# A change to a kernel

A Trainium2 kernel in Tile. Each change is traced through the code before it is run; then its result is given, and at the end why.

## The inputs

From the reference program:

~~~python
D_MODEL = 1024
BATCH = 1
SEQ = 256
DEPTH = 2
HEAD_DIM = 64
A_HEADS = 6
A_WIDTH = A_HEADS * HEAD_DIM
B_Q_HEADS = 6
B_KV_HEADS = 2
B_WIDTH = B_Q_HEADS * HEAD_DIM
B_KV_WIDTH = B_KV_HEADS * HEAD_DIM
C_HEADS = 4
C_WIDTH = C_HEADS * HEAD_DIM
D_MIX = A_WIDTH + B_WIDTH + C_WIDTH
IN_SPLITS = (3 * A_WIDTH, A_WIDTH, 2 * A_HEADS, 2 * A_HEADS,
             B_WIDTH, B_KV_WIDTH, B_KV_WIDTH,
             2 * C_WIDTH, C_WIDTH, C_WIDTH, C_WIDTH)
D_IN = sum(IN_SPLITS)
CONV_K = 5
GDN_CHUNK = 64
HGRN_CHUNK = 64
Q_BLOCK = 128
GRID_W = 64
ROPE_AXIS_DIM = HEAD_DIM // 2
ROPE_THETA = 10000.0
MEM_TOKENS = 256
X_HEADS = 4
X_HEAD_DIM = D_MODEL // X_HEADS
D_FF = 2816
N_EXPERTS = 8
TOP_K = 2
D_FF_EXPERT = 3584
MOE_BLOCK = 128
N_DENSE = (DEPTH + 1) // 2
N_MOE = DEPTH // 2
DN_ALPHA = (2 * DEPTH) ** 0.25
DN_BETA = (8 * DEPTH) ** -0.25
LN_EPS = 1e-5
RMS_EPS = 1e-6
kernel_name = 'hybrid_parallel_heads_deepnorm_encoder'
~~~

The reference program's inputs, by name, type and shape:

~~~text
x: float32 [1, 256, 1024]
mem: float32 [1, 256, 1024]
w_in: float32 [2, 1024, 3480]
conv_w: float32 [2, 5, 1152]
gdn_a_log: float32 [2, 2, 6]
gdn_dt_bias: float32 [2, 2, 6]
gdn_norm_w: float32 [2, 64]
q_norm_w: float32 [2, 64]
k_norm_w: float32 [2, 64]
hgrn_lb_logits: float32 [2, 256]
hgrn_norm_w: float32 [2, 64]
w_out: float32 [2, 1024, 1024]
ln1_g: float32 [2, 1024]
ln1_b: float32 [2, 1024]
xq: float32 [2, 1024, 1024]
xk: float32 [2, 1024, 1024]
xv: float32 [2, 1024, 1024]
xo: float32 [2, 1024, 1024]
ln2_g: float32 [2, 1024]
ln2_b: float32 [2, 1024]
ffn_wg: float32 [1, 1024, 2816]
ffn_wu: float32 [1, 1024, 2816]
ffn_wd: float32 [1, 2816, 1024]
moe_router: float32 [1, 1024, 8]
moe_wg: float32 [1, 8, 1024, 3584]
moe_wu: float32 [1, 8, 1024, 3584]
moe_wd: float32 [1, 8, 3584, 1024]
ln3_g: float32 [2, 1024]
ln3_b: float32 [2, 1024]
~~~

## The kernel

This version passes the check below. Parts that the changes do not touch are left out, as marked.

~~~python
import math
from contextlib import ExitStack, contextmanager
import numpy as np
import concourse.bass as bass
import concourse.tile as tile
from concourse import mybir
from concourse._compat import with_exitstack
F32 = mybir.dt.float32
F32R = mybir.dt.float32r
I32 = mybir.dt.int32
U32 = mybir.dt.uint32
AF = mybir.ActivationFunctionType
OP = mybir.AluOpType
AX = mybir.AxisListType
PSUM = bass.MemoryType.PSUM
P = 128
D = 1024
KT = D // P
S = 256
NH = S // P
L = 2
HD = 64
AH, AW = 6, 384
CH, CW = 4, 256
D_IN = 3480
D_FF = 2816
NE = 8
FE = 3584
XH = 4
ALPHA = (2 * L) ** 0.25
LN_EPS = 1e-5
RMS_EPS = 1e-6
NRAW = 5
LEVELS = (16, 8, 4, 2, 1)
def _constants():
# ... lines 36 to 39 left out
    parts = {}
# ... lines 41 to 47 left out
    parts["iotas"] = np.concatenate([np.tile(p[None, :], (P, 1)), np.tile(NE - np.arange(NE)[None, :], (P, 1))], 1)
# ... lines 49 to 52 left out
    hm, pm = [], []
# ... lines 54 to 75 left out
    ang = np.stack([(tok // 64).astype(np.float32)[:, None] * inv,
                    (tok % 64).astype(np.float32)[:, None] * inv], 1).astype(np.float64)
    cos, sin = np.cos(ang), np.sin(ang)
    ct = np.stack([cos, cos], 2).reshape(NH, P, 64).transpose(1, 0, 2)
    st = np.stack([-sin, sin], 2).reshape(NH, P, 64).transpose(1, 0, 2)
    parts["cos"], parts["sin"] = ct, st
    cols, where = [], {}
    at = 0
    for k, v in parts.items():
        v = np.asarray(v, np.float32).reshape(P, -1)
        where[k] = (at, v.shape[1])
        at += v.shape[1]
        cols.append(v)
    return np.concatenate(cols, 1), where
def _vec(a, n, **k):
    return a
@with_exitstack
def tile_encoder(ctx: ExitStack, tc: tile.TileContext, a: dict, out: bass.AP, cw: dict, dbg=None, stop=None):
    nc = tc.nc
    V, A, G, T, SY = nc.vector, nc.scalar, nc.gpsimd, nc.tensor, nc.sync
    R_ = lambda ap: ap.bitcast(F32)
    def D_(name, ap):
        if dbg is not None and name in dbg:
            SY.dma_start(dbg[name], ap)
    con = ctx.enter_context(tc.tile_pool(name="con", bufs=1))
    act = ctx.enter_context(tc.tile_pool(name="act", bufs=1))
    psa = ctx.enter_context(tc.tile_pool(name="psa", bufs=4, space=PSUM))
    psb = ctx.enter_context(tc.tile_pool(name="psb", bufs=4, space=PSUM))
    A.preload_act_table_set("natural_log_exp_and_others")
    def bank(pool, tag, name, dt=F32):
        return pool.tile([P, 512], dt, name=name, tag=tag)
    def small(name, shape):
        n, w = cw[name]
        t = con.tile([P, w], F32, name="c_" + name)
        A.dma_start(t, a["consts"][:, n:n + w])
        return t
    ident = small("ident", None)
    strict = small("strict", None).rearrange("p (d j) -> p d j", d=2)
    incl = small("incl", None).rearrange("p (d j) -> p d j", d=2)
    tri = small("tri", None).rearrange("p (d j) -> p d j", d=2)
    blk64 = small("blk64", None)
    before = small("before", None)
    iotas = small("iotas", None)
    i32 = small("i32", None)
    sl32 = small("sl32", None).rearrange("p (d j) -> p d j", d=2)
    pm = small("pm", None).rearrange("p (l j) -> p l j", l=6)
    cost = small("cos", None).rearrange("p (h j) -> p h j", h=2)
    sint = small("sin", None).rearrange("p (h j) -> p h j", h=2)
    n0, w0 = cw["hm"]
    n1, w1 = cw["strict32"]
    hm = con.tile([P, w0 + w1], F32R, name="hm")
    with tc.tile_pool(name="tmp0", bufs=1) as tmp0:
        hmr = tmp0.tile([P, w0 + w1], F32, name="hmr")
        A.dma_start(hmr, a["consts"][:, n0:n0 + w0 + w1])
        V.tensor_copy(hm, hmr)
    strict32 = hm[:, w0:].rearrange("p (d j) -> p d j", d=2)
    hm = hm[:, :w0].rearrange("p (d l j) -> p d l j", d=2, l=6)
    ones = con.tile([P, P], F32, name="ones")
    G.memset(ones, 1.0)
    kc = con.tile([P, 4], F32, name="kc")
# ... lines 136 to 138 left out
    G.memset(kc[:, 3:4], LN_EPS)
    eps_b, l8_b, z_b, lne_b = (kc[:, i:i + 1] for i in range(4))
    rows = con.tile([P, L, 280], F32, name="rows")
    A.dma_start(rows, a["rows"][None].to_broadcast([P, L, 280]))
    cwt = con.tile([P, L, 9, 5], F32, name="cwt")
    A.dma_start(cwt, a["conv"].rearrange("l p f k -> p l f k"))
    rth = con.tile([P, KT, NE], F32R, name="rth")
    rtl = con.tile([P, KT, NE], F32R, name="rtl")
    nega = con.tile([P, L, 12], F32, name="nega")
    lb = con.tile([P, 2, CW], F32, name="lb")
    A.activation(nega, rows[:, :, 0:12], AF.Exp)
    V.tensor_scalar(nega, nega, -1.0, None, op0=OP.mult)
    with tc.tile_pool(name="tmp1", bufs=1) as tmp1:
        rt = tmp1.tile([P, KT, NE], F32, name="rt")
        A.dma_start(rt, a["moe_router"][0].rearrange("(k p) e -> p k e", p=P))
        V.tensor_copy(rth, rt)
        V.tensor_sub(rtl, rt, R_(rth))
        lbt = tmp1.tile([P, 2, CW], F32, name="lbt")
        A.dma_start(lbt, a["lbl"][None].to_broadcast([P, 2, CW]))
        V.tensor_max(lb[:, 0], lbt[:, 0], lbt[:, 1])
        V.tensor_sub(lbt[:, 0], lbt[:, 0], lb[:, 0])
        V.tensor_sub(lbt[:, 1], lbt[:, 1], lb[:, 0])
        A.activation(lbt, lbt, AF.Exp)
        V.tensor_add(lb[:, 0], lbt[:, 0], lbt[:, 1])
        V.reciprocal(lb[:, 1], lb[:, 0])
        V.tensor_mul(lb[:, 0], lbt[:, 1], lb[:, 1])
        V.tensor_scalar(lb[:, 1], lb[:, 0], -1.0, 1.0, op0=OP.mult, op1=OP.add)
    x = act.tile([P, NH, D], F32, name="x")
    A.dma_start(x, a["x"].rearrange("(h p) d -> p h d", p=P))
    def opT(name):
        return (act.tile([P, KT, S], F32R, name=name + "h", tag="opTh"),
                act.tile([P, KT, S], F32R, name=name + "l", tag="opTl"))
    wst = ctx.enter_context(ExitStack())
    rawp = [wst.enter_context(tc.tile_pool(name="WR", bufs=2))]
    split = [None]
    ln_end = []
    @contextmanager
    def weights(name, bufs=2, side="left"):
        if split[0] is not None:
            yield
            return
        with tc.tile_pool(name="W" + name, bufs=bufs, side=side, reuse_waits="tile") as pool:
            split[0] = pool
            yield
            split[0] = None
    def wload(src, n0, n1, late=()):
        n = n0 * n1
        W = split[0]
        raw = rawp[0].tile([P, 2048], F32, name="wr")
        SY.dma_start(raw[:, :n].rearrange("p (a b) -> p a b", a=n0), src)
        h = W.tile([P, 2048], F32R, name="wh")
        l = W.tile([P, 2048], F32R, name="wl")
        c = n // 2
        with ExitStack() as es:
            for i in late:
                es.enter_context(tc.issue_after(i.ins))
            for s in (slice(0, c), slice(c, n)):
                A.activation(h[:, s], raw[:, s], AF.Copy)
                V.tensor_sub(l[:, s], raw[:, s], R_(h[:, s]))
        v = lambda t: t[:, :n].rearrange("p (a b) -> p a b", a=n0)
        return v(h), v(l)
    def run(steps):
        for _ in steps:
            pass
    def together(*parts):
        done = [0.0] * len(parts)
        live = list(range(len(parts)))
        while live:
            i = min(live, key=lambda i: done[i])
            try:
                done[i] = next(parts[i])
            except StopIteration:
                live.remove(i)
    def proj_feat(*args):
        run(proj_feat_steps(*args))
    def proj_tok(*args):
        run(proj_tok_steps(*args))
    def proj_feat_steps(src, c0, ncol, xh, xl, evac):
        wv = src.rearrange("(k p) n -> p k n", p=P)
        for c in range(0, ncol, 256):
            w = min(256, ncol - c)
            wh, wl = wload(wv[:, :, c0 + c:c0 + c + w], KT, w)
            for f in range(w // P):
                ps = bank(psb, "pb", "ps_f")
                fs = slice(f * P, (f + 1) * P)
                for k in range(KT):
                    T.matmul(ps[:, :S], wh[:, k, fs], xh[:, k, :], start=k == 0, stop=False)
                    T.matmul(ps[:, :S], wh[:, k, fs], xl[:, k, :], start=False, stop=False)
                    T.matmul(ps[:, :S], wl[:, k, fs], xh[:, k, :], start=False, stop=k == KT - 1)
                    yield
                evac(c // P + f, ps[:, :S])
    def proj_tok_steps(src, c0, w, xh, xl, evac):
        wv = src.rearrange("(k p) n -> p k n", p=P)
        pss = [bank(psb, "pb", "ps_t") for _ in range(NH)]
# ... lines 233 to 242 left out
        for hf in range(NH):
            evac(hf, pss[hf][:, :w])
    def evac_split(h, l, ps):
        return A.activation(h, ps, AF.Copy), V.tensor_sub(l, ps, R_(h))
    def rms_rstd(dst, ss, n, bias=None):
        A.activation(dst, ss, AF.Ln, bias=eps_b, scale=1.0 / n)
        A.activation(dst, dst, AF.Exp, scale=-0.5, bias=z_b if bias is None else bias)
    def slots(pool, tag, size, bufs):
        def g(name, dims, dt=F32):
            n = math.prod(dims)
            assert n <= size
            t = pool.tile([P, size], dt, name=name, tag=tag, bufs=bufs)[:, :n]
            if len(dims) == 1:
                return t
            names = [f"d{i}" for i in range(len(dims))]
            return t.rearrange(f"p ({' '.join(names)}) -> p {' '.join(names)}",
                               **{k: v for k, v in zip(names[1:], dims[1:])})
        return g
    def log_sig(dst, src):
        A.activation(dst, src, AF.Exp, scale=-1.0)
        A.activation(dst, dst, AF.Ln, bias=1.0)
    def sigm(dst, src):
        log_sig(dst, src)
        A.activation(dst, dst, AF.Exp, scale=-1.0)
    def mixer(l, xh, xl, kctx, xctx):
        wi = a["w_in"][l]
        with tc.tile_pool(name=f"mx{l}", bufs=1) as M, ExitStack() as mctx:
            M1 = mctx.enter_context(tc.tile_pool(name=f"mw{l}", bufs=1))
            g2 = slots(M, "g2", 512, 4)
            g_ = slots(M, "a15", AW, 22)
            wctx = ExitStack()
            wctx.enter_context(weights(f"m{l}", side="right"))
            cpad = M1.tile([P, 9, S + 4], F32, name="cpad", tag="big")
            G.memset(cpad[:, :, 0:2], 0.0)
            G.memset(cpad[:, :, S + 2:S + 4], 0.0)
            qs = M.tile([P, 9, S], F32, name="qs")
            def ev_conv(f, ps):
                A.activation(cpad[:, f, 2:S + 2], ps, AF.Copy)
                cv = cwt[:, l, f]
                V.tensor_scalar(qs[:, f], cpad[:, f, 0:S], cv[:, 0:1], None, op0=OP.mult)
                for t in range(1, 5):
                    V.scalar_tensor_tensor(qs[:, f], cpad[:, f, t:t + S], cv[:, t:t + 1], qs[:, f],
                                           op0=OP.mult, op1=OP.add)
                sgm = g2("sgm", (S,))
                sigm(sgm, qs[:, f])
                V.tensor_mul(qs[:, f], qs[:, f], sgm)
            def A1():
                beta = M.tile([P, NH, 12], F32, name="beta")
                ld = M.tile([P, NH, 12], F32, name="ld")
                dt = M.tile([P, 3, NH, 12], F32, name="dt")
# ... lines 293 to 323 left out
                ef = M.tile([P, NH, 2, 12], F32, name="ef")
                cdp = M.tile([P, 4, 2, 3], F32, name="cdp")
                ldm = M.tile([P, NH, 2, 12], F32, name="ldm")
# ... lines 327 to 344 left out
                fb = M.tile([P, NH, 12], F32, name="fb")
# ... lines 346 to 379 left out
                small_t = lambda nm, bufs: M1.tile([P, AH, 32], F32, name=nm, bufs=bufs)
                pview = lambda nm: bank(psa, "pa", nm)[:, :192].rearrange("p (h i) -> p h i", h=AH)
                U, Tt = {}, {}
                rb = M1.tile([P, 32, 32], F32, name="rb")
                rt = M1.tile([P, 32, 32], F32, name="rt32")
                wm = M1.tile([P, 32, 32], F32, name="wm")
                tm = M1.tile([P, 256], F32, name="tm32")
# ... lines 387 to 407 left out
                wb = M1.tile([P, 32, 32], F32, name="rb")
# ... lines 409 to 415 left out
                for ch in chains:
# ... lines 417 to 423 left out
                    Y = small_t("Y", 4)
# ... lines 425 to 436 left out
            def A2(k_t, v_t, beta, ef, cdp, fb, AT, U64, col_b):
                n_mm = [0]
                def mm(*args, **kw):
                    n_mm[0] += 1
                    T.matmul(*args, **kw)
# ... lines 442 to 473 left out
                for step in range(4):
                    for d in range(2):
# ... lines 476 to 495 left out
                        s_new = M.tile([P, 3, 64], F32, name="sa", bufs=6)
# ... lines 497 to 502 left out
                for hf in range(NH):
# ... lines 504 to 538 left out
                    for f in range(3):
                        T.transpose(ps[:, f * P:(f + 1) * P], oa[:, 2 * f:2 * f + 2].rearrange("p h d -> p (h d)"), ident)
                    o = (slice(None), slice(0, 3), slice(hf * P, hf * P + P))
                    evac_split(mh[o], ml[o], ps[:, :AW].rearrange("p (f t) -> p f t", f=3))
            proj_feat(wi, 0, 3 * AW, xh, xl, ev_conv)
            zs = [g_("zs", (AH, HD)) for _ in range(NH)]
            bd = M.tile([P, NH, 24], F32, name="bd")
            def ev_z(hf, ps):
                V.tensor_copy(bd[:, hf], ps[:, AW:AW + 24])
                z = ps[:, :AW].rearrange("p (h d) -> p h d", h=AH)
                sigm(zs[hf], z)
                V.tensor_mul(zs[hf], zs[hf], z)
            proj_tok(wi, 3 * AW, AW + 24, xh, xl, ev_z)
            a1 = A1()
            c2 = slots(M1, "c2", 512, 6)
            qc = c2("qc", (2, S))
            def ev_q(f, ps):
                sgm = g2("sgm", (S,))
                sigm(sgm, ps)
                V.scalar_tensor_tensor(qc[:, f], sgm, 0.125, ps, op0=OP.mult, op1=OP.mult)
            sg = [c2("sg", (2, CW)) for _ in range(NH)]
            ci = c2("ci", (NH, CW))
            vb = M1.tile([P, NH, 2, HD], F32, name="vb")
            cg = c2("cg", (NH, CW))
            def ev_c0(hf, ps):
                V.tensor_copy(vb[:, hf].rearrange("p h d -> p (h d)"), ps[:, 0:128])
                log_sig(sg[hf][:, 0], ps[:, 128:384])
            def ev_c1(hf, ps):
                log_sig(sg[hf][:, 1], ps[:, 0:256])
                V.tensor_copy(ci[:, hf], ps[:, 256:512])
            proj_tok(wi, 2072, 384, xh, xl, ev_c0)
            proj_tok(wi, 2456, 512, xh, xl, ev_c1)
            proj_feat(wi, 2968, CW, xh, xl, ev_q)
            proj_tok(wi, 3224, 256, xh, xl, lambda hf, ps: sigm(cg[:, hf], ps))
            qk = [M1.tile([P, 8, HD], F32, name="qk", bufs=2) for _ in range(NH)]
            proj_tok(wi, 1560, 512, xh, xl,
                     lambda hf, ps: A.activation(qk[hf], ps.rearrange("p (h d) -> p h d", h=8), AF.Copy))
            wctx.close()
            M2 = mctx.enter_context(tc.tile_pool(name=f"my{l}", bufs=1))
            mh, ml = opT("mix")
            mixer_c(l, M, M1, M2, sg, qc, ci, cg, mh, ml)
            mixer_b(l, M, M2, g2, qk, vb, mh, ml)
            mctx.close()
            kv = kctx.enter_context(tc.tile_pool(name=f"kv{l}", bufs=1, side="right", reuse_waits="tile"))
            kx = kv.tile([P, KT, S], F32, name="kx")
            vx = kv.tile([P, NH, D], F32, name="vx")
            xctx.enter_context(weights(f"k{l}", side="right"))
            with tc.tile_pool(name=f"me{l}", bufs=1, side="right", reuse_waits="tile") as ME:
                together(A2(*a1), memory_kv(l, ME, kx, vx))
        return mh, ml, kx, vx
    def memory_kv(l, ME, kx, vx):
        memh = ME.tile([P, KT, S], F32R, name="memh")
        meml = ME.tile([P, KT, S], F32R, name="meml")
        mr = rawp[0].tile([P, 2048], F32, name="wr").rearrange("p (k t) -> p k t", k=KT)
        SY.dma_start(mr, a["memT"].rearrange("(k p) t -> p k t", p=P))
        for k0 in (0, 4):
            evac_split(memh[:, k0:k0 + 4], meml[:, k0:k0 + 4], mr[:, k0:k0 + 4])
        n = 0
        for _ in proj_feat_steps(a["xk"][l], 0, D, memh, meml, lambda f, ps: A.activation(kx[:, f], ps, AF.Copy)):
            n += 1
            yield n / 128
        for c in range(2):
            for _ in proj_tok_steps(a["xv"][l], c * 512, 512, memh, meml,
                                    lambda hf, ps: A.activation(vx[:, hf, c * 512:c * 512 + 512], ps, AF.Copy)):
                n += 2
                yield n / 128
    def head_norm(M, o, nh, gate, tag):
        sq = M.tile([P, nh, HD], F32, name="sq" + tag, bufs=1)
        A.activation(sq, o, AF.Square)
        ss = M.tile([P, 2, nh], F32, name="ss" + tag, bufs=2)
        V.tensor_reduce(ss[:, 0], sq, axis=AX.X, op=OP.add)
        rms_rstd(ss[:, 1], ss[:, 0], HD)
        V.tensor_mul(o, o, ss[:, 1, :, None].to_broadcast([P, nh, HD]))
        V.tensor_mul(o, o, gate)
    def softmax_rows(M, ps, n, scale, pt):
        st = M.tile([P, 3, n], F32, name="sm", bufs=3)
        V.tensor_reduce(st[:, 0], ps, axis=AX.X, op=OP.max)
        V.tensor_scalar(st[:, 0], st[:, 0], -scale, None, op0=OP.mult)
        for i in range(n):
            A.activation(pt[:, i], ps[:, i], AF.Exp, scale=scale, bias=st[:, 0, i:i + 1], accum_out=st[:, 1, i:i + 1])
        V.reciprocal(st[:, 2], st[:, 1])
        for i in range(n):
            V.tensor_scalar(pt[:, i], pt[:, i], st[:, 2, i:i + 1], None, op0=OP.mult)
    def mixer_b(l, M, M2, g_, qk, vb, mh, ml):
        qkT = [M2.tile([P, 2, S], F32, name="qkT", bufs=2) for _ in range(2)]
        for hf in range(NH):
            q = qk[hf]
            rt = g_("rt", (8, HD))
            A.activation(rt, q, AF.Square)
            ss = M.tile([P, 2, 8], F32, name="ssb", bufs=2)
            V.tensor_reduce(ss[:, 0], rt, axis=AX.X, op=OP.add)
            rms_rstd(ss[:, 1], ss[:, 0], HD)
            V.tensor_mul(q, q, ss[:, 1, :, None].to_broadcast([P, 8, HD]))
            G.tensor_mul(q[:, 0:6], q[:, 0:6], rows[:, l, None, 88:152].to_broadcast([P, 6, HD]))
            G.tensor_mul(q[:, 6:8], q[:, 6:8], rows[:, l, None, 152:216].to_broadcast([P, 2, HD]))
            sw = g_("sw", (8, 2, 2, 16))
            qv = q.rearrange("p h (a b f) -> p h a b f", a=2, b=2)
            sv = sint[:, hf].rearrange("p (a b f) -> p a b f", a=2, b=2)
            for a_ in range(2):
                for b in range(2):
                    V.tensor_mul(sw[:, :, a_, b], qv[:, :, a_, 1 - b], sv[:, a_, b, None, :].to_broadcast([P, 8, 16]))
            V.tensor_mul(q, q, cost[:, hf, None, :].to_broadcast([P, 8, HD]))
            swf = sw.rearrange("p h a b f -> p h (a b f)")
            ro = rt[:, 0:6].rearrange("p (t e) d -> p t e d", e=2)
            for e in range(2):
                V.tensor_add(ro[:, :, e], q[:, 3 * e:3 * e + 3], swf[:, 3 * e:3 * e + 3])
            V.tensor_add(rt[:, 6:8], q[:, 6:8], swf[:, 6:8])
            ps = bank(psb, "pb", "ps_qT").rearrange("p (f t) -> p f t", f=4)
            for f in range(4):
                T.transpose(ps[:, f], rt[:, 2 * f:2 * f + 2].rearrange("p h d -> p (h d)"), ident)
            for i in range(2):
                A.activation(qkT[i][:, :, hf * P:hf * P + P], ps[:, 2 * i:2 * i + 2], AF.Copy)
        for t in range(3):
            for e in range(2):
                h = e * 3 + t
                r = slice(e * 64, e * 64 + 64)
                PT = g_("PT", (2, S))
                ps = bank(psb, "pb", "ps_sc").rearrange("p (h k) -> p h k", h=2)
                for hf in range(NH):
                    T.matmul(ps[:, hf], qkT[t // 2][r, t % 2, hf * P:hf * P + P], qkT[1][r, 1, :], start=True, stop=True)
                pt = g_("pt", (2, S))
                softmax_rows(M, ps, 2, 0.125, pt)
                pp = bank(psb, "pb", "ps_PT").rearrange("p (k q) -> p k q", k=2)
                for hf in range(NH):
                    for k in range(2):
                        T.transpose(pp[:, k, hf * P:hf * P + P], pt[:, hf, k * P:k * P + P], ident)
                A.activation(PT, pp, AF.Copy)
                po = bank(psb, "pb", "ps_ob")
                oe = slice((h % 2) * 64, (h % 2) * 64 + 64)
                for k in range(2):
                    T.matmul(po[oe, :S], vb[:, k, e, :], PT[:, k, :], start=k == 0, stop=k == 1)
                evac_split(mh[oe, 3 + h // 2, :], ml[oe, 3 + h // 2, :], po[oe, :S])
    def mixer_c(l, MS, MX, M, sg, qc, ci, cg, mh, ml):
        g_ = slots(M, "c", 512, 11)
        kf, lfh, lfl = [], [], []
        for hf in range(NH):
            sl = g_("sl", (2, CW))
            A.activation(sl, sg[hf], AF.Exp, scale=-1.0)
            if l > 0:
                V.tensor_mul(sl, sl, lb[:, 1, None, :].to_broadcast([P, 2, CW]))
                V.tensor_add(sl, sl, lb[:, 0, None, :].to_broadcast([P, 2, CW]))
                A.activation(sg[hf], sl, AF.Ln)
            else:
# ... lines 682 to 684 left out
            lfh.append(M.tile([P, 2, CW], F32R, name="lfh", bufs=2))
            lfl.append(M.tile([P, 2, CW], F32R, name="lfl", bufs=2))
# ... lines 687 to 690 left out
        for hf in range(NH):
# ... lines 692 to 697 left out
        ks = g_("ks", (2, S))
        V.tensor_add(ks, kT[0], kT[1])
        qd = [g_("qd", (2, S)) for _ in range(2)]
        cd = [M.tile([P, 2, 8], F32, name="cd", bufs=2) for _ in range(2)]
        pa = g_("pa", (NH, CH, 32))
        for hf in range(NH):
            tok = slice(hf * P, hf * P + P)
            X = MX.tile([P, 2, 6, 2, P], F32, name="X", tag="big")
            for d in range(2):
                for hp in range(2):
                    for l0 in (0, 3):
                        ps = bank(psb, "pb", "ps_X")[:, :AW]
                        rhs = hm[:, d, l0:l0 + 3].rearrange("p l t -> p (l t)")
                        fs = slice(hp * P, hp * P + P)
                        T.matmul(ps, lfh[hf][:, d, fs], rhs, start=True, stop=False)
                        T.matmul(ps, lfl[hf][:, d, fs], rhs, start=False, stop=True)
                        A.activation(X[:, d, l0:l0 + 3, hp], ps.rearrange("p (l t) -> p l t", l=3), AF.Exp)
            kx, qx = (rawp[0].tile([P, 2048], F32, name="wr")[:, :1280].rearrange("p (l h t) -> p l h t", l=5, h=2)
                      for _ in range(2))
            for li, h in enumerate(LEVELS):
                bv = lambda t: t.rearrange("p h (b two t) -> p h b two t", two=2, t=h)
                for d in range(2):
                    V.tensor_mul(bv(kx[:, li])[:, :, :, d], bv(X[:, d, li])[:, :, :, d], bv(kT[d][:, :, tok])[:, :, :, d])
                    G.tensor_mul(bv(qx[:, li])[:, :, :, 1 - d], bv(X[:, d, li])[:, :, :, 1 - d],
                                 bv(qc[:, :, tok])[:, :, :, 1 - d])
            for d in range(2):
# ... lines 724 to 742 left out
        SA = {}
# ... lines 744 to 769 left out
        for hf in range(NH):
# ... lines 771 to 797 left out
    def gains(l, i, pool, tag):
        lp = pool.tile([P, 2, D], F32, name=tag)
        A.dma_start(lp, a["lnp"][l, 2 * i:2 * i + 2][None].to_broadcast([P, 2, D]))
        return lp
    def resid_ln(l, i, pool, srcs, final=None, rows_ready=None, lp=None):
        lp = lp or gains(l, i, pool, "lp")
        st = act.tile([P, NH, 2, 6], F32, name="bst", bufs=2)
        mv = act.tile([P, NH, 4], F32, name="mv", bufs=2)
        def add(hf, c, ps, first=True):
            xs = x[:, hf, c * 512:c * 512 + 512]
            if first:
                V.scalar_tensor_tensor(xs, xs, ALPHA, ps, op0=OP.mult, op1=OP.add)
            else:
                V.tensor_add(xs, xs, ps)
        th, tl = opT("xT") if final is None else (None, None)
        def norm(hf):
            for c in range(2):
                V.bn_stats(st[:, hf, c], x[:, hf, c * 512:c * 512 + 512])
            V.bn_aggr(mv[:, hf, 0:2], st[:, hf])
            A.activation(mv[:, hf, 2:3], mv[:, hf, 1:2], AF.Ln, bias=lne_b)
            A.activation(mv[:, hf, 2:3], mv[:, hf, 2:3], AF.Exp, scale=-0.5, bias=z_b)
            for c in range(2):
                cs = slice(c * 512, c * 512 + 512)
                V.scalar_tensor_tensor(x[:, hf, cs], x[:, hf, cs], mv[:, hf, 0:1], lp[:, 0, cs], op0=OP.subtract, op1=OP.mult)
                V.scalar_tensor_tensor(x[:, hf, cs], x[:, hf, cs], mv[:, hf, 2:3], lp[:, 1, cs], op0=OP.mult, op1=OP.add)
                if final is not None:
                    final(hf, c)
                    continue
                ps = bank(psb, "pb", "ps_xT").rearrange("p (k t) -> p k t", k=4)
                for k in range(4):
                    T.transpose(ps[:, k, :], x[:, hf, (4 * c + k) * P:(4 * c + k + 1) * P], ident)
                o = (slice(None), slice(4 * c, 4 * c + 4), slice(hf * P, (hf + 1) * P))
                ln_end[:] = evac_split(th[o], tl[o], ps)
        srcs(add, norm)
        if rows_ready is not None:
            for hf in range(NH):
                rows_ready(hf)
        return th, tl
    def tok_out(w, xh, xl):
        def srcs(add, norm):
            proj_tok(w, 0, 512, xh, xl, lambda hf, ps: add(hf, 0, ps))
            wv = w.rearrange("(k p) n -> p k n", p=P)
            ws = [wload(wv[:, kh * 4:kh * 4 + 4, 512:1024], 4, 512) for kh in range(2)]
            for hf in range(NH):
                ps = bank(psb, "pb", "ps_t")
                ts = slice(hf * P, (hf + 1) * P)
                for k in range(KT):
                    wh, wl = ws[k // 4]
                    T.matmul(ps, xh[:, k, ts], wh[:, k % 4], start=k == 0, stop=False)
                    T.matmul(ps, xh[:, k, ts], wl[:, k % 4], start=False, stop=False)
                    T.matmul(ps, xl[:, k, ts], wh[:, k % 4], start=False, stop=k == KT - 1)
                add(hf, 1, ps)
            for hf in range(NH):
                norm(hf)
        return srcs
    def cross(l, mh, ml, kx, vx, rows_pool=None):
        with tc.tile_pool(name=f"cx{l}", bufs=1, reuse_waits="tile") as C, weights(f"c{l}", 4):
            qx = C.tile([P, KT, S], F32, name="qx", tag="qx")
            xh, xl = resid_ln(l, 0, C, tok_out(a["w_out"][l], mh, ml))
            oh, ol = opT("ox")
            def probs(h):
                ps = bank(psa, "pa", "ps_xs").rearrange("p (q k) -> p q k", q=2)
                for hf in range(NH):
                    for k in range(2):
                        T.matmul(ps[:, hf], qx[:, 2 * h + k, hf * P:hf * P + P], kx[:, 2 * h + k, :],
                                 start=k == 0, stop=k == 1)
                pt = C.tile([P, NH, S], F32, name="pt", tag="pt", bufs=2)
                softmax_rows(C, ps, NH, 1.0 / 16, pt)
                return pt
            def values(h, pt):
                pp = bank(psa, "pa", "ps_xp").rearrange("p (k q) -> p k q", k=2)
                for hf in range(NH):
                    for k in range(2):
                        T.transpose(pp[:, k, hf * P:hf * P + P], pt[:, hf, k * P:k * P + P], ident)
                PT = C.tile([P, 2, S], F32, name="PT", bufs=2)
                A.activation(PT, pp, AF.Copy)
                po = bank(psa, "pa", "ps_xo").rearrange("p (f q) -> p f q", f=2)
                for f in range(2):
                    fs = slice((2 * h + f) * P, (2 * h + f + 1) * P)
                    for k in range(2):
                        T.matmul(po[:, f], vx[:, k, fs], PT[:, k, :], start=k == 0, stop=k == 1)
                evac_split(oh[:, 2 * h:2 * h + 2], ol[:, 2 * h:2 * h + 2], po)
            pt = None
            for h in range(XH):
                proj_feat(a["xq"][l], h * 256, 256, xh, xl,
                          lambda f, ps: A.activation(qx[:, 2 * h + f], ps, AF.Copy))
                if h:
                    values(h - 1, pt)
                pt = probs(h)
            values(XH - 1, pt)
            if l < L - 1:
                return resid_ln(l, 1, C, tok_out(a["xo"][l], oh, ol))
            tok = [rows_pool.tile([P, NH, D], F32R, name=n) for n in ("xtokh", "xtokl")]
            def ready(hf):
                A.activation(tok[0][:, hf], x[:, hf], AF.Copy)
                V.tensor_sub(tok[1][:, hf], x[:, hf], R_(tok[0][:, hf]))
                G.tensor_scalar(x[:, hf], x[:, hf], ALPHA, None, op0=OP.mult)
            return resid_ln(l, 1, C, tok_out(a["xo"][l], oh, ol), rows_ready=ready), tok
    def ffn(l, i, xh, xl):
        with tc.tile_pool(name=f"ff{l}", bufs=1) as FP, weights(f"f{l}", 4):
            wg = a["ffn_wg"][i].rearrange("(k p) n -> p k n", p=P)
            wu = a["ffn_wu"][i].rearrange("(k p) n -> p k n", p=P)
            wd = a["ffn_wd"][i].rearrange("(k p) n -> p k n", p=P)
            nch = D_FF // 256
            def srcs(add, norm):
# ... lines 903 to 921 left out
                for c in range(nch):
                    hh = FP.tile([P, 2, S], F32R, name="hh", bufs=3)
                    hl = FP.tile([P, 2, S], F32R, name="hl", bufs=3)
                    gs = FP.tile([P, 2, S], F32, name="gs", bufs=2)
# ... lines 926 to 943 left out
                down(*prev)
            return resid_ln(l, 2, FP, srcs)
    def moe(l, i, xh, xl, xth, xtl):
        wgs, wus, wds = a["moe_wg"][i], a["moe_wu"][i], a["moe_wd"][i]
        with tc.tile_pool(name="mo", bufs=1) as O:
            pr = bank(psb, "pb", "ps_rt")
            for k in range(KT):
                T.matmul(pr[0:NE, :S], rth[:, k], xh[:, k], start=k == 0, stop=False)
                T.matmul(pr[0:NE, :S], rth[:, k], xl[:, k], start=False, stop=False)
                T.matmul(pr[0:NE, :S], rtl[:, k], xh[:, k], start=False, stop=k == KT - 1)
            lgT = O.tile([P, S], F32, name="lgT")
            V.tensor_copy(lgT[0:NE], pr[0:NE, :S])
            ps = bank(psb, "pb", "ps_r")
            pl = ps[:, :2 * NE].rearrange("p (h e) -> p h e", h=NH)
            for hf in range(NH):
                T.transpose(pl[:, hf], lgT[0:NE, hf * P:hf * P + P], ident[0:NE, 0:NE])
            sm = lambda nm: O.tile([P, NH, NE], F32, name=nm)
            bc = lambda ap: ap[:, :, None].to_broadcast([P, NH, NE])
            lg, eq, oh1, oh2, gate, sel = (sm(n) for n in ("lg", "eq", "oh1", "oh2", "gate", "sel"))
            m = O.tile([P, 6, NH], F32, name="m12")
# ... lines 964 to 989 left out
            cnt = O.tile([P, NE + 1], F32, name="cnt")
# ... lines 991 to 993 left out
            cnti = O.tile([P, NE + 1], I32, name="cnti")
# ... lines 995 to 999 left out
            def gather(es, sl):
                n = len(es)
                pd = O.tile([P, NH, 2, P], F32R, name="pd")
# ... lines 1003 to 1009 left out
                for part, src in (("h", xth), ("l", xtl)):
                    if turn[0]:
                        g = O.tile([P, KT, 2, P], F32R, name="xg" + part, tag="xg" + part)
                    else:
                        g = act.tile([P, KT, S], F32R, name="xg" + part, tag="opT" + part).rearrange("p k (j t) -> p k j t", j=2)
# ... lines 1015 to 1024 left out
            def expert_run(pairs, sl, late=False):
                NC = FE // 512
                pend = []
                def gate_up(e, gh, gl, c, late=False):
# ... lines 1029 to 1041 left out
                    hs = O.tile([P, 512], F32, name="hs", bufs=2)
# ... lines 1043 to 1045 left out
                def down(e, c, hs, ye):
# ... lines 1047 to 1050 left out
                    hh = O.tile([P, 4, P], F32R, name="hh", bufs=2)
                    hl = O.tile([P, 4, P], F32R, name="hl", bufs=2)
# ... lines 1053 to 1062 left out
                def combine(e, ye):
                    ys = O.tile([P, D], F32, name="ys", bufs=1)
                    pg = O.tile([P, NH, P], F32, name="pg", bufs=1)
# ... lines 1066 to 1071 left out
                    pgT = O.tile([P, S], F32, name="pgT", bufs=1)
# ... lines 1073 to 1081 left out
                def flush():
                    e, c, hs, ye = pend.pop()
                    if c == 0:
                        ye[:] = [bank(psb, "pb", "ps_ye") for _ in range(2)]
                    down(e, c, hs, ye)
                    if c == NC - 1:
                        combine(e, ye)
# ... lines 1089 to 1103 left out
            with tc.If(big > P):
                for e in range(NE):
                    ce = nc.values_load(cnti[0:1, e:e + 1], min_val=0, max_val=S)
                    with tc.If(ce > P):
                        expert_run([[e]], slot2)
            A.preload_act_table_set("natural_log_exp_and_others")
            def last(add, norm):
                for hf in range(NH):
                    norm(hf)
            resid_ln(l, 2, O, last, lp=gains(l, 2, rawp[0], "wr"), final=lambda hf, c: SY.dma_start(
                out[hf * P:(hf + 1) * P, c * 512:c * 512 + 512], x[:, hf, c * 512:c * 512 + 512]))
    xh, xl = opT("x0")
    with tc.tile_pool(name="xin", bufs=1) as xin:
        xt = xin.tile([P, KT, S], F32, name="xt")
        SY.dma_start(xt, a["xT"].rearrange("(k p) t -> p k t", p=P))
        for k0 in (0, 4):
            evac_split(xh[:, k0:k0 + 4], xl[:, k0:k0 + 4], xt[:, k0:k0 + 4])
    for l in range(L):
        xctx = ctx.enter_context(ExitStack())
        kctx = ctx.enter_context(ExitStack())
        mh, ml, kx, vx = mixer(l, xh, xl, kctx, xctx)
        xctx.close()
        if l == L - 1:
            wst.close()
            rawp[0] = ctx.enter_context(tc.tile_pool(name="WR2", bufs=NRAW))
            split[0] = ctx.enter_context(tc.tile_pool(name="W2", bufs=4))
            rows_pool = ctx.enter_context(tc.tile_pool(name="xtok", bufs=1))
            (xh, xl), tok = cross(l, mh, ml, kx, vx, rows_pool)
        else:
            xh, xl = cross(l, mh, ml, kx, vx)
        kctx.close()
        D_(f"ln2_{l}", x)
        if l % 2 == 0:
            xh, xl = ffn(l, l // 2, xh, xl)
            D_(f"ln3_{l}", x)
            if stop == l:
# ... lines 1140 to 1145 left out
    rows = np.concatenate([f["gdn_a_log"].reshape(L, 12), f["gdn_dt_bias"].reshape(L, 12), f["gdn_norm_w"],
                           f["q_norm_w"], f["k_norm_w"], f["hgrn_norm_w"]], 1)
# ... lines 1148 to 1156 left out
def kernel(**inputs):
# ... lines 1158 to 1162 left out
    for name, arr in arrays.items():
        feeds[f"in_{name}_dram"] = arr
        aps[name] = nc.dram_tensor(f"in_{name}_dram", arr.shape, mybir.dt.from_np(arr.dtype), kind="ExternalInput").ap()
    out = nc.dram_tensor("out_0_dram", (S, D), F32, kind="ExternalOutput").ap()
# ... lines 1167 to 1171 left out
~~~

## The check

Each version is built for the chip and then run in the instruction-level simulator with its race detector on. The run must end, and the outputs must be finite and agree with the reference within bounds. A version can fail by a data race, a semaphore race, a deadlock, NaN or inf, wrong values, a read of memory that it has not written, or a refusal by the build. The simulator fills memory that was never written with NaN and refuses most reads of bytes that still belong to an earlier tile. Tile gives a tile its slot at its first write; tiles of one tag take their slots in the order in which the code first writes them, while other ready work may be reordered; a deadlock over slots is found when the kernel is built. The race detector takes semaphore waits and drains, with what follows from them, as order. Queue order serves between TensorE's matmuls and transposes, except in the row-tile case below; on another engine it does not order a compute instruction's write after an earlier compute instruction's read, whatever the distance. It also counts as data races, when nothing orders them, two engines on one PSUM bank and 32-partition quadrant, reads included; two matmuls from different row tiles of one tiling mode into one bank and quadrant; and two Pool instructions in which different Q7 cores both read or both write the same 16 partitions, the cores being counted from each operand's start partition. A wait on an engine's compute instruction covers its earlier compute instructions. Most reads of SBUF or PSUM bytes last written under another tensor's name are refused, padding included.

## Change 1, to the kernel above

~~~diff
--- before.py
+++ after.py
@@ -79,6 +79,8 @@
     ct = np.stack([cos, cos], 2).reshape(NH, P, 64).transpose(1, 0, 2)
     st = np.stack([-sin, sin], 2).reshape(NH, P, 64).transpose(1, 0, 2)
     parts["cos"], parts["sin"] = ct, st
+    for k in ("hm", "strict32"):
+        parts[k] = parts.pop(k)
     cols, where = [], {}
     at = 0
     for k, v in parts.items():
@@ -104,32 +106,27 @@
     A.preload_act_table_set("natural_log_exp_and_others")
     def bank(pool, tag, name, dt=F32):
         return pool.tile([P, 512], dt, name=name, tag=tag)
-    def small(name, shape):
+    c_all = con.tile([P, cw["hm"][0]], F32, name="consts")
+    def small(name):
         n, w = cw[name]
-        t = con.tile([P, w], F32, name="c_" + name)
-        A.dma_start(t, a["consts"][:, n:n + w])
-        return t
-    ident = small("ident", None)
-    strict = small("strict", None).rearrange("p (d j) -> p d j", d=2)
-    incl = small("incl", None).rearrange("p (d j) -> p d j", d=2)
-    tri = small("tri", None).rearrange("p (d j) -> p d j", d=2)
-    blk64 = small("blk64", None)
-    before = small("before", None)
-    iotas = small("iotas", None)
-    i32 = small("i32", None)
-    sl32 = small("sl32", None).rearrange("p (d j) -> p d j", d=2)
-    pm = small("pm", None).rearrange("p (l j) -> p l j", l=6)
-    cost = small("cos", None).rearrange("p (h j) -> p h j", h=2)
-    sint = small("sin", None).rearrange("p (h j) -> p h j", h=2)
+        return c_all[:, n:n + w]
+    ident = small("ident")
+    strict = small("strict").rearrange("p (d j) -> p d j", d=2)
+    incl = small("incl").rearrange("p (d j) -> p d j", d=2)
+    tri = small("tri").rearrange("p (d j) -> p d j", d=2)
+    blk64 = small("blk64")
+    before = small("before")
+    iotas = small("iotas")
+    i32 = small("i32")
+    sl32 = small("sl32").rearrange("p (d j) -> p d j", d=2)
+    pm = small("pm").rearrange("p (l j) -> p l j", l=6)
+    cost = small("cos").rearrange("p (h j) -> p h j", h=2)
+    sint = small("sin").rearrange("p (h j) -> p h j", h=2)
     n0, w0 = cw["hm"]
     n1, w1 = cw["strict32"]
-    hm = con.tile([P, w0 + w1], F32R, name="hm")
-    with tc.tile_pool(name="tmp0", bufs=1) as tmp0:
-        hmr = tmp0.tile([P, w0 + w1], F32, name="hmr")
-        A.dma_start(hmr, a["consts"][:, n0:n0 + w0 + w1])
-        V.tensor_copy(hm, hmr)
-    strict32 = hm[:, w0:].rearrange("p (d j) -> p d j", d=2)
-    hm = hm[:, :w0].rearrange("p (d l j) -> p d l j", d=2, l=6)
+    hm_all = con.tile([P, w0 + w1], F32R, name="hm")
+    strict32 = hm_all[:, w0:].rearrange("p (d j) -> p d j", d=2)
+    hm = hm_all[:, :w0].rearrange("p (d l j) -> p d l j", d=2, l=6)
     ones = con.tile([P, P], F32, name="ones")
     G.memset(ones, 1.0)
     kc = con.tile([P, 4], F32, name="kc")
@@ -139,22 +136,31 @@
     G.memset(kc[:, 3:4], LN_EPS)
     eps_b, l8_b, z_b, lne_b = (kc[:, i:i + 1] for i in range(4))
     rows = con.tile([P, L, 280], F32, name="rows")
-    A.dma_start(rows, a["rows"][None].to_broadcast([P, L, 280]))
     cwt = con.tile([P, L, 9, 5], F32, name="cwt")
-    A.dma_start(cwt, a["conv"].rearrange("l p f k -> p l f k"))
     rth = con.tile([P, KT, NE], F32R, name="rth")
     rtl = con.tile([P, KT, NE], F32R, name="rtl")
     nega = con.tile([P, L, 12], F32, name="nega")
     lb = con.tile([P, 2, CW], F32, name="lb")
-    A.activation(nega, rows[:, :, 0:12], AF.Exp)
-    V.tensor_scalar(nega, nega, -1.0, None, op0=OP.mult)
-    with tc.tile_pool(name="tmp1", bufs=1) as tmp1:
-        rt = tmp1.tile([P, KT, NE], F32, name="rt")
-        A.dma_start(rt, a["moe_router"][0].rearrange("(k p) e -> p k e", p=P))
+    x = act.tile([P, NH, D], F32, name="x")
+    def load_first():
+        SY.dma_start(cwt, a["conv"].rearrange("l p f k -> p l f k"))
+        SY.dma_start(c_all, a["consts"][:, 0:n0])
+        SY.dma_start(rows, a["rows"][None].to_broadcast([P, L, 280]))
+        A.activation(nega, rows[:, :, 0:12], AF.Exp)
+        V.tensor_scalar(nega, nega, -1.0, None, op0=OP.mult)
+    def load_rest(M):
+        SY.dma_start(x, a["x"].rearrange("(h p) d -> p h d", p=P))
+        w = (w0 + w1) // 2
+        for i, nm in enumerate(("rt32", "wm")):
+            t = M.tile([P, 32, 32], F32, name=nm).rearrange("p a b -> p (a b)")[:, :w]
+            SY.dma_start(t, a["consts"][:, n0 + i * w:n0 + i * w + w])
+            V.tensor_copy(hm_all[:, i * w:i * w + w], t)
+        rt = M.tile([P, 256], F32, name="tm32")[:, :KT * NE].rearrange("p (k e) -> p k e", k=KT)
+        SY.dma_start(rt, a["moe_router"][0].rearrange("(k p) e -> p k e", p=P))
         V.tensor_copy(rth, rt)
         V.tensor_sub(rtl, rt, R_(rth))
-        lbt = tmp1.tile([P, 2, CW], F32, name="lbt")
-        A.dma_start(lbt, a["lbl"][None].to_broadcast([P, 2, CW]))
+        lbt = M.tile([P, 32, 32], F32, name="rb").rearrange("p a b -> p (a b)")[:, :2 * CW].rearrange("p (i c) -> p i c", i=2)
+        SY.dma_start(lbt, a["lbl"][None].to_broadcast([P, 2, CW]))
         V.tensor_max(lb[:, 0], lbt[:, 0], lbt[:, 1])
         V.tensor_sub(lbt[:, 0], lbt[:, 0], lb[:, 0])
         V.tensor_sub(lbt[:, 1], lbt[:, 1], lb[:, 0])
@@ -163,28 +169,26 @@
         V.reciprocal(lb[:, 1], lb[:, 0])
         V.tensor_mul(lb[:, 0], lbt[:, 1], lb[:, 1])
         V.tensor_scalar(lb[:, 1], lb[:, 0], -1.0, 1.0, op0=OP.mult, op1=OP.add)
-    x = act.tile([P, NH, D], F32, name="x")
-    A.dma_start(x, a["x"].rearrange("(h p) d -> p h d", p=P))
     def opT(name):
         return (act.tile([P, KT, S], F32R, name=name + "h", tag="opTh"),
                 act.tile([P, KT, S], F32R, name=name + "l", tag="opTl"))
+    ln_end = []
     wst = ctx.enter_context(ExitStack())
-    rawp = [wst.enter_context(tc.tile_pool(name="WR", bufs=2))]
-    split = [None]
-    ln_end = []
+    raws, parts = [], []
+    def rotate(ring):
+        ring.append(ring.pop(0))
+        return ring[-1]
     @contextmanager
-    def weights(name, bufs=2, side="left"):
-        if split[0] is not None:
+    def weights(name, bufs=2, side="left", ring=parts):
+        with tc.tile_pool(name="W" + name, bufs=bufs, side=side, reuse_waits="tile") as pool:
+            ring += [pool] * bufs
             yield
-            return
-        with tc.tile_pool(name="W" + name, bufs=bufs, side=side, reuse_waits="tile") as pool:
-            split[0] = pool
-            yield
-            split[0] = None
+            ring[:] = [r for r in ring if r is not pool]
+    ctx.enter_context(weights("r", 2, ring=raws))
     def wload(src, n0, n1, late=()):
         n = n0 * n1
-        W = split[0]
-        raw = rawp[0].tile([P, 2048], F32, name="wr")
+        W = rotate(parts)
+        raw = rotate(raws).tile([P, 2048], F32, name="wr")
         SY.dma_start(raw[:, :n].rearrange("p (a b) -> p a b", a=n0), src)
         h = W.tile([P, 2048], F32R, name="wh")
         l = W.tile([P, 2048], F32R, name="wl")
@@ -264,14 +268,12 @@
     def sigm(dst, src):
         log_sig(dst, src)
         A.activation(dst, dst, AF.Exp, scale=-1.0)
-    def mixer(l, xh, xl, kctx, xctx):
+    def mixer(l, xh, xl, kctx):
         wi = a["w_in"][l]
-        with tc.tile_pool(name=f"mx{l}", bufs=1) as M, ExitStack() as mctx:
-            M1 = mctx.enter_context(tc.tile_pool(name=f"mw{l}", bufs=1))
+        with tc.tile_pool(name=f"mx{l}", bufs=1, reuse_waits="tile") as M, ExitStack() as mctx:
+            M1 = mctx.enter_context(tc.tile_pool(name=f"mw{l}", bufs=1, reuse_waits="tile"))
             g2 = slots(M, "g2", 512, 4)
-            g_ = slots(M, "a15", AW, 22)
-            wctx = ExitStack()
-            wctx.enter_context(weights(f"m{l}", side="right"))
+            g_ = slots(M, "a15", AW, 21)
             cpad = M1.tile([P, 9, S + 4], F32, name="cpad", tag="big")
             G.memset(cpad[:, :, 0:2], 0.0)
             G.memset(cpad[:, :, S + 2:S + 4], 0.0)
@@ -540,7 +542,12 @@
                         T.transpose(ps[:, f * P:(f + 1) * P], oa[:, 2 * f:2 * f + 2].rearrange("p h d -> p (h d)"), ident)
                     o = (slice(None), slice(0, 3), slice(hf * P, hf * P + P))
                     evac_split(mh[o], ml[o], ps[:, :AW].rearrange("p (f t) -> p f t", f=3))
-            proj_feat(wi, 0, 3 * AW, xh, xl, ev_conv)
+            pf = proj_feat_steps(wi, 0, 3 * AW, xh, xl, ev_conv)
+            if l == 0:
+                for _ in range(2 * KT + 1):
+                    next(pf)
+                load_first()
+            run(pf)
             zs = [g_("zs", (AH, HD)) for _ in range(NH)]
             bd = M.tile([P, NH, 24], F32, name="bd")
             def ev_z(hf, ps):
@@ -549,6 +556,8 @@
                 sigm(zs[hf], z)
                 V.tensor_mul(zs[hf], zs[hf], z)
             proj_tok(wi, 3 * AW, AW + 24, xh, xl, ev_z)
+            if l == 0:
+                load_rest(M1)
             a1 = A1()
             c2 = slots(M1, "c2", 512, 6)
             qc = c2("qc", (2, S))
@@ -558,7 +567,7 @@
                 V.scalar_tensor_tensor(qc[:, f], sgm, 0.125, ps, op0=OP.mult, op1=OP.mult)
             sg = [c2("sg", (2, CW)) for _ in range(NH)]
             ci = c2("ci", (NH, CW))
-            vb = M1.tile([P, NH, 2, HD], F32, name="vb")
+            vb = M.tile([P, NH, 2, HD], F32, name="vb")
             cg = c2("cg", (NH, CW))
             def ev_c0(hf, ps):
                 V.tensor_copy(vb[:, hf].rearrange("p h d -> p (h d)"), ps[:, 0:128])
@@ -570,26 +579,25 @@
             proj_tok(wi, 2456, 512, xh, xl, ev_c1)
             proj_feat(wi, 2968, CW, xh, xl, ev_q)
             proj_tok(wi, 3224, 256, xh, xl, lambda hf, ps: sigm(cg[:, hf], ps))
-            qk = [M1.tile([P, 8, HD], F32, name="qk", bufs=2) for _ in range(NH)]
+            qk = [M.tile([P, 8, HD], F32, name="qk", bufs=2) for _ in range(NH)]
             proj_tok(wi, 1560, 512, xh, xl,
                      lambda hf, ps: A.activation(qk[hf], ps.rearrange("p (h d) -> p h d", h=8), AF.Copy))
-            wctx.close()
-            M2 = mctx.enter_context(tc.tile_pool(name=f"my{l}", bufs=1))
+            wst.close()
+            M2 = mctx.enter_context(tc.tile_pool(name=f"my{l}", bufs=1, reuse_waits="tile"))
             mh, ml = opT("mix")
             mixer_c(l, M, M1, M2, sg, qc, ci, cg, mh, ml)
-            mixer_b(l, M, M2, g2, qk, vb, mh, ml)
             mctx.close()
+            wst.enter_context(weights(f"k{l}", side="right"))
             kv = kctx.enter_context(tc.tile_pool(name=f"kv{l}", bufs=1, side="right", reuse_waits="tile"))
             kx = kv.tile([P, KT, S], F32, name="kx")
             vx = kv.tile([P, NH, D], F32, name="vx")
-            xctx.enter_context(weights(f"k{l}", side="right"))
             with tc.tile_pool(name=f"me{l}", bufs=1, side="right", reuse_waits="tile") as ME:
-                together(A2(*a1), memory_kv(l, ME, kx, vx))
+                together(A2(*a1), mixer_b(l, M, g2, qk, vb, mh, ml), memory_kv(l, ME, kx, vx))
         return mh, ml, kx, vx
     def memory_kv(l, ME, kx, vx):
         memh = ME.tile([P, KT, S], F32R, name="memh")
         meml = ME.tile([P, KT, S], F32R, name="meml")
-        mr = rawp[0].tile([P, 2048], F32, name="wr").rearrange("p (k t) -> p k t", k=KT)
+        mr = rotate(raws).tile([P, 2048], F32, name="wr").rearrange("p (k t) -> p k t", k=KT)
         SY.dma_start(mr, a["memT"].rearrange("(k p) t -> p k t", p=P))
         for k0 in (0, 4):
             evac_split(memh[:, k0:k0 + 4], meml[:, k0:k0 + 4], mr[:, k0:k0 + 4])
@@ -619,8 +627,8 @@
         V.reciprocal(st[:, 2], st[:, 1])
         for i in range(n):
             V.tensor_scalar(pt[:, i], pt[:, i], st[:, 2, i:i + 1], None, op0=OP.mult)
-    def mixer_b(l, M, M2, g_, qk, vb, mh, ml):
-        qkT = [M2.tile([P, 2, S], F32, name="qkT", bufs=2) for _ in range(2)]
+    def mixer_b(l, M, g_, qk, vb, mh, ml):
+        qkT = [M.tile([P, 2, S], F32, name="qkT", bufs=2) for _ in range(2)]
         for hf in range(NH):
             q = qk[hf]
             rt = g_("rt", (8, HD))
@@ -656,6 +664,7 @@
                 ps = bank(psb, "pb", "ps_sc").rearrange("p (h k) -> p h k", h=2)
                 for hf in range(NH):
                     T.matmul(ps[:, hf], qkT[t // 2][r, t % 2, hf * P:hf * P + P], qkT[1][r, 1, :], start=True, stop=True)
+                yield (e + 2 * t + 0.33) / 6
                 pt = g_("pt", (2, S))
                 softmax_rows(M, ps, 2, 0.125, pt)
                 pp = bank(psb, "pb", "ps_PT").rearrange("p (k q) -> p k q", k=2)
@@ -663,11 +672,13 @@
                     for k in range(2):
                         T.transpose(pp[:, k, hf * P:hf * P + P], pt[:, hf, k * P:k * P + P], ident)
                 A.activation(PT, pp, AF.Copy)
+                yield (e + 2 * t + 0.67) / 6
                 po = bank(psb, "pb", "ps_ob")
                 oe = slice((h % 2) * 64, (h % 2) * 64 + 64)
                 for k in range(2):
                     T.matmul(po[oe, :S], vb[:, k, e, :], PT[:, k, :], start=k == 0, stop=k == 1)
                 evac_split(mh[oe, 3 + h // 2, :], ml[oe, 3 + h // 2, :], po[oe, :S])
+                yield (e + 2 * t + 1) / 6
     def mixer_c(l, MS, MX, M, sg, qc, ci, cg, mh, ml):
         g_ = slots(M, "c", 512, 11)
         kf, lfh, lfl = [], [], []
@@ -712,7 +723,7 @@
                         T.matmul(ps, lfh[hf][:, d, fs], rhs, start=True, stop=False)
                         T.matmul(ps, lfl[hf][:, d, fs], rhs, start=False, stop=True)
                         A.activation(X[:, d, l0:l0 + 3, hp], ps.rearrange("p (l t) -> p l t", l=3), AF.Exp)
-            kx, qx = (rawp[0].tile([P, 2048], F32, name="wr")[:, :1280].rearrange("p (l h t) -> p l h t", l=5, h=2)
+            kx, qx = (rotate(raws).tile([P, 2048], F32, name="wr")[:, :1280].rearrange("p (l h t) -> p l h t", l=5, h=2)
                       for _ in range(2))
             for li, h in enumerate(LEVELS):
                 bv = lambda t: t.rearrange("p h (b two t) -> p h b two t", two=2, t=h)
@@ -851,7 +862,9 @@
                 norm(hf)
         return srcs
     def cross(l, mh, ml, kx, vx, rows_pool=None):
-        with tc.tile_pool(name=f"cx{l}", bufs=1, reuse_waits="tile") as C, weights(f"c{l}", 4):
+        with tc.tile_pool(name=f"cx{l}", bufs=1, reuse_waits="tile") as C, ExitStack() as es:
+            if l < L - 1:
+                es.enter_context(weights(f"c{l}"))
             qx = C.tile([P, KT, S], F32, name="qx", tag="qx")
             xh, xl = resid_ln(l, 0, C, tok_out(a["w_out"][l], mh, ml))
             oh, ol = opT("ox")
@@ -894,7 +907,7 @@
                 G.tensor_scalar(x[:, hf], x[:, hf], ALPHA, None, op0=OP.mult)
             return resid_ln(l, 1, C, tok_out(a["xo"][l], oh, ol), rows_ready=ready), tok
     def ffn(l, i, xh, xl):
-        with tc.tile_pool(name=f"ff{l}", bufs=1) as FP, weights(f"f{l}", 4):
+        with tc.tile_pool(name=f"ff{l}", bufs=1, reuse_waits="tile") as FP, weights(f"f{l}"):
             wg = a["ffn_wg"][i].rearrange("(k p) n -> p k n", p=P)
             wu = a["ffn_wu"][i].rearrange("(k p) n -> p k n", p=P)
             wd = a["ffn_wd"][i].rearrange("(k p) n -> p k n", p=P)
@@ -945,7 +958,7 @@
             return resid_ln(l, 2, FP, srcs)
     def moe(l, i, xh, xl, xth, xtl):
         wgs, wus, wds = a["moe_wg"][i], a["moe_wu"][i], a["moe_wd"][i]
-        with tc.tile_pool(name="mo", bufs=1) as O:
+        with tc.tile_pool(name="mo", bufs=1, reuse_waits="tile") as O:
             pr = bank(psb, "pb", "ps_rt")
             for k in range(KT):
                 T.matmul(pr[0:NE, :S], rth[:, k], xh[:, k], start=k == 0, stop=False)
@@ -1110,24 +1123,23 @@
             def last(add, norm):
                 for hf in range(NH):
                     norm(hf)
-            resid_ln(l, 2, O, last, lp=gains(l, 2, rawp[0], "wr"), final=lambda hf, c: SY.dma_start(
+            resid_ln(l, 2, O, last, lp=gains(l, 2, rotate(raws), "wr"), final=lambda hf, c: SY.dma_start(
                 out[hf * P:(hf + 1) * P, c * 512:c * 512 + 512], x[:, hf, c * 512:c * 512 + 512]))
     xh, xl = opT("x0")
     with tc.tile_pool(name="xin", bufs=1) as xin:
         xt = xin.tile([P, KT, S], F32, name="xt")
-        SY.dma_start(xt, a["xT"].rearrange("(k p) t -> p k t", p=P))
         for k0 in (0, 4):
-            evac_split(xh[:, k0:k0 + 4], xl[:, k0:k0 + 4], xt[:, k0:k0 + 4])
+            ks = slice(k0, k0 + 4)
+            SY.dma_start(xt[:, ks], a["xT"].rearrange("(k p) t -> p k t", p=P)[:, ks])
+            evac_split(xh[:, ks], xl[:, ks], xt[:, ks])
+    wst.enter_context(weights("a", side="right"))
     for l in range(L):
-        xctx = ctx.enter_context(ExitStack())
         kctx = ctx.enter_context(ExitStack())
-        mh, ml, kx, vx = mixer(l, xh, xl, kctx, xctx)
-        xctx.close()
+        mh, ml, kx, vx = mixer(l, xh, xl, kctx)
         if l == L - 1:
-            wst.close()
-            rawp[0] = ctx.enter_context(tc.tile_pool(name="WR2", bufs=NRAW))
-            split[0] = ctx.enter_context(tc.tile_pool(name="W2", bufs=4))
-            rows_pool = ctx.enter_context(tc.tile_pool(name="xtok", bufs=1))
+            ctx.enter_context(weights("r2", NRAW - 2, ring=raws))
+            ctx.enter_context(weights("2"))
+            rows_pool = ctx.enter_context(tc.tile_pool(name="xtok", bufs=1, reuse_waits="tile"))
             (xh, xl), tok = cross(l, mh, ml, kx, vx, rows_pool)
         else:
             xh, xl = cross(l, mh, ml, kx, vx)
~~~

### Trace

1. Hunks in order.
- `_constants`: `hm` and `strict32` move to the end of `parts`.
- `small` returns a view of one tile `c_all` [P, n0]. `hm_all` is allocated and filled later.
- DMAs of `rows`, `cwt`, `x`, `rt`, `lbt` move into `load_first` and `load_rest(M)`, on SY. Staging uses tags rt32, wm, tm32, rb of M1.
- `rawp` and `split` become rings `raws` and `parts`. `weights` appends a pool to a ring.
- `mixer`: `reuse_waits="tile"`, a15 slots 22 to 21, `wctx` removed.
- The first projection is stepped `2 * KT + 1` times before `load_first()`.
- `load_rest(M1)` comes before `A1()`.
- `vb`, `qk`, `qkT` move to M. `wst.close()` replaces `wctx.close()`. Pool `Wk{l}` enters `wst` before `kv`.
- `mixer_b` becomes a generator inside `together`; it uses psb tag pb.
- `cross`, `ffn`, `moe`, main loop: pool counts and lifetimes. The xT DMA is split in two.

2. Constant offsets. After the pops, `hm` starts at n0 and `strict32` at n0+w0. Every other part lies below n0, so `c_all[:, n:n + w]` is in bounds. `rhs = hm[:, d, l0:l0 + 3]` fills `ps` of width AW = 384, so j = 128 and w0 = 2·6·128 = 1536. The width w1 is in the left-out part of `_constants`. If j = 128 then w1 = 256 and w = 896 ≤ 1024; if j = 32 then w = 800. The d=2 split makes w1 even, so two halves cover `hm_all`.

3. Does `load_first` come before the first reader of `cwt`? The call is `proj_feat_steps(wi, 0, 1152, ...)`. For c = 0, w = 256, so f takes 0 and 1. The `yield` sits inside `for k in range(KT)`, and `evac(c // P + f, ps[:, :S])` follows that loop.
- next 1 to 8: f = 0, k = 0..7; each stops at the `yield`.
- next 9: resumes after k = 7, leaves the loop and runs `evac(0, ...)`, then f = 1, k = 0.
- next 10 to 16: f = 1, k = 1..7.
- next 17: runs `evac(1, ...)`, then `wload` for c = 256 and the matmuls of k = 0.

`2 * KT + 1` = 17, so `ev_conv(0)` and `ev_conv(1)` are both traced before `load_first()`.

4. What `ev_conv` reads. `cv = cwt[:, l, f]` is used in `V.tensor_scalar(qs[:, f], cpad[:, f, 0:S], cv[:, 0:1], ...)` and in four `scalar_tensor_tensor` with `cv[:, t:t + 1]`. The only writer of `cwt` is now `SY.dma_start(cwt, ...)` in `load_first`; the earlier `A.dma_start(cwt, ...)` is removed. In trace order the ten VectorE reads of `cwt[:, 0, 0]` and `cwt[:, 0, 1]` precede that write. Dependencies follow trace order, so the reads have no producer to wait on. The DMA covers the whole tile and counts as a write after those reads. For f = 0 and 1 the pointer scalars therefore come from bytes that nothing has written under the name `cwt`. For f = 2..8 the reads follow the DMA and are sound.

5. How this shows. A tile gets its slot at its first write, and here a read comes first. Three outcomes are open. The build may object to a read of a tile without a slot. The simulator may refuse the read. Or NaN fill may flow through `qs[:, 0:2]` into `sigm` and on into the mixer. The Trainium skill does not say which applies. The root in each case is a read of unwritten memory, and it does not depend on the schedule.

6. Other early readers before `load_first`. `ev_conv` also reads `cpad`, which has two memsets and the ScalarE copy as writers, and `sigm` uses immediates only. `wload` and the matmuls read no constant. The part of `proj_tok_steps` that is left out is traced after `load_first`. `ident`, `rows` and `nega` are first needed in `A1()` or later, after their loads.

7. `load_rest`. `x` is first read in `resid_ln`, much later. Outside `load_rest`, `hm`, `lb` and `strict32` are read in `mixer_c`, after `load_rest(M1)`. Tags rt32, wm and rb have shape [P, 32, 32] and tm32 [P, 256], each with one slot. Every staging tile is written by its DMA, read by VectorE or ScalarE within `load_rest`, and released before `A1` writes the same tag. No wait points backward. All DMAs are fp32 to fp32, which is legal on SY. The casts to F32R stay on VectorE.

8. Ring contents.
- Start: `raws` = [Wr, Wr], `parts` = [Wa, Wa].
- `wst.close()` in layer 0 empties `parts`. The printed part of `mixer_c` uses only `rotate(raws)`: two tiles per hf in two slots, as before.
- Then `parts` = [k0, k0]. `cross` adds c0 twice and removes it; `ffn` does the same with f0.
- Layer 1 projects from k0, closes it, opens k1, and adds "2" and r2 (3 bufs, making 5 raw slots = NRAW).

`rotate` never meets an empty ring in the printed code. In `tok_out`, two `wload` pairs stay live together, and four slots are available. The live counts in `ffn` and `gate_up` are left out.

9. Pool order on the right side. `Wk{l}` opens below `kv` and `me`, which close first. For l = 1 the entry order on `ctx` is wst, Wr, kctx, r2, W2, xtok, and the unwind reverses it, with `Wk1` closing last on the right side. `Wr` now sits on the left under all later pools, so the nesting holds.

10. pb slots under `together`. Tag pb has 4 banks. `proj_tok_steps` holds 2 accumulators across its yields. `mixer_b` holds `ps_sc` over its first yield only: `pp` is consumed by `A.activation(PT, pp, AF.Copy)` before the second yield, and `po` before the third. That makes 3 live banks. The printed `A2` line uses `ps` whose pool is left out; one short-lived bank would make 4, which fits. Longer holds cannot be determined from the printed lines. Tag g2 (4 slots) holds PT alone over yields, plus any use in `A2`.

11. Space. The total cannot be formed with the left-out tiles. M grows by 1 + 4 + 4 KiB and shrinks by 1.5 KiB. The weight pools per phase stay at 64 KiB for h and l. A refusal for space is possible but not shown.

12. Weighing. The fault in steps 3 to 5 is certain from the printed lines: 17 steps trace two `ev_conv` calls before the only write of `cwt`. It is met in the first projection of layer 0. The a15 slot count, the pb slots and the SBUF total are possible build faults that rest on unseen lines, so they rank lower. The forecast is a failure by a read of memory never written. NaN or a build refusal are the alternative forms of the same fault.

Verdict before the run: it reads memory that it has not written, or goes out of bounds (chance of passing: 6 in 100).

### Result

The version read memory that it had not written, or went out of bounds.

~~~text
RuntimeError: Attempt to read data for sbuf tensor cwt_78 (id: 11) accessed memory that's uninitialized
~~~

## Trying a fix

Steps 3 and 4 found it: `cwt_78` is the tile `cwt`, whose taps `ev_conv` reads for f = 0 and 1 before `load_first()` writes them. The repair needs that DMA traced before stepping; moving it alone keeps the larger constant loads after the 17 steps.

~~~diff
--- before.py
+++ after.py
@@ -144,5 +144,4 @@
     x = act.tile([P, NH, D], F32, name="x")
     def load_first():
-        SY.dma_start(cwt, a["conv"].rearrange("l p f k -> p l f k"))
         SY.dma_start(c_all, a["consts"][:, 0:n0])
         SY.dma_start(rows, a["rows"][None].to_broadcast([P, L, 280]))
@@ -545,4 +544,5 @@
             pf = proj_feat_steps(wi, 0, 3 * AW, xh, xl, ev_conv)
             if l == 0:
+                SY.dma_start(cwt, a["conv"].rearrange("l p f k -> p l f k"))
                 for _ in range(2 * KT + 1):
                     next(pf)
~~~

Every `ev_conv` now follows the only write of `cwt`, so each tap read waits for the DMA. No tile, slot or byte is added, and `rows` and `c_all` still load before their printed readers. The build had already succeeded when the read failed, so space and slot deadlocks are unlikely. A later fault that this read hid, such as a race between `mixer_b` and `A2`, remains possible. Chance of passing: 80 in 100.

The patched version passed the check.

The run confirms that with the `cwt` load traced before the stepping loop the version passes; it was not run on a chip. The patch cures the fault. It gives up tracing this small load behind the first weight blocks, while `c_all` and `rows` stay behind the 17 steps. Calling `load_first()` after `KT` steps, before any `evac`, would also put the load ahead of its readers (by the trace, not run). So the try asks too much where it says that the repair needs the DMA before stepping: it needs it before the ninth step, which runs `evac(0, ...)`.

## Why change 1 failed

The deciding rule is Tile's: it draws dependencies in the order in which the code traces instructions, so a read traced before the first write waits on nothing. Before the change `A.dma_start(cwt, ...)` was traced ahead of `mixer` and protected these reads. A chip would be harmed as well (not run): `qs` for f = 0 and 1 would be built from stale SBUF bytes.

The trace in hindsight. One sentence of step 11 is false: the weight pools for h and l take 64 KiB per partition only from `cross` onward, where four slots of 16 KiB are open; inside `mixer` at most a single pool of two slots is open, 32 KiB, before and after the change. The last sentence of step 6 is false in part: `rows` and `nega` are first read inside `load_first()`, by `A.activation(nega, rows[:, :, 0:12], AF.Exp)` and the `V.tensor_scalar` after it, not in `A1()`; each read is traced after its writer, so they are safe. Neither slip bore on the verdict. Steps 3 and 4 decided it and hold. The result settles step 5: the simulator refused the read, with no build objection and no NaN first. The patched version keeps the 21 a15 slots, the pb use under `together`, the rings and the pool sizes, so the doubts of steps 8, 10, 11 and 12 are closed for the check. Steps 2, 6, 7, 8, 10 and 11 rested partly on left-out lines: the width w1, `proj_tok_steps`, the first readers in `A1`, `ffn`, `gate_up` and the banks of `A2`.

To carry over. When a load is moved behind a counted number of steps of a generator, run the generator by hand and note which callbacks execute between yields; code after an inner loop runs on the step following that loop's last yield. The load must be traced before the first instruction that reads its tile, in a callback or elsewhere.
